# A change to a kernel

A Trainium2 kernel in raw Bass. Each change is traced through the code before it is run; then its result is given, and at the end why.

## The inputs

From the reference program:

~~~python
D_MODEL = 1024
BATCH = 1
SEQ = 1024
DEPTH = 1
N_HEADS = 8
HEAD_DIM = 64
ATT_WIDTH = N_HEADS * HEAD_DIM
PATTERNS = ((128, 1), (512, 4), (2048, 16))
SSM_GROUPS = 16
SSM_GROUP_CH = 16
SSM_WIDTH = SSM_GROUPS * SSM_GROUP_CH
SSM_STATE = 64
D_FF = 2048
CONV_W = 3
IN_WIDTH = 3 * ATT_WIDTH + SSM_WIDTH + 2 * D_MODEL
EPS = 1e-6
NEG_INF = -1e30
CHUNK = 128
A_GROUPS = 8
A_WIDTH = 512
A_HEAD = A_WIDTH // A_GROUPS
B_WIDTH = 512
CONV_WIDTH = 3
C_WIDTH = 512
POOL_WINDOWS = (2, 4, 8, 16)
C_GROUP = C_WIDTH // len(POOL_WINDOWS)
IN_TOTAL = 3 * A_WIDTH + 4 * B_WIDTH + 2 * C_WIDTH + 3 * D_MODEL
RMS_EPS = 1e-6
LN_EPS = 1e-5
_first_inputs = second_inputs
_narrow_inputs = second_inputs
_drawn_inputs = setup_inputs
def setup_inputs(seed=0):
    out = dict(first_inputs(seed))
    for name, value in second_inputs(seed + 1).items():
        if name != "x":
            out[name + "_2"] = value
    return out
def setup_inputs(seed=0):
    import zlib
    import numpy as np
    out = dict(_drawn_inputs(seed))
    spreads = {}
    factors = {'g_mix': 8.0,
     'b_gate': 8.0,
     'a_re': 64.0,
     'a_im': 46.8,
     'log_dt': 55.544,
     'b_re': 64.0,
     'b_im': 57.88,
     'c_re': 64.0,
     'c_im': 58.752,
     'b_glu': 8.0,
     'g_ffn': 5.034,
     'b_conv': 7.328}
    for name, (base, spread) in spreads.items():
        noise = np.random.default_rng([zlib.crc32(name.encode()), seed]).standard_normal(out[name].shape)
        drawn = base * np.exp(spread * noise) if base else spread * noise
        out[name] = __import__('jax').numpy.asarray(drawn.astype(out[name].dtype))
    for name, factor in factors.items():
        out[name] = (out[name] * factor).astype(out[name].dtype)
    return out
~~~

## The kernel

This version passes the check below. Parts that the changes do not touch are left out, as marked.

~~~python
from contextlib import ExitStack, contextmanager
import numpy as np
import concourse.bass as bass
from concourse import mybir
ACT = mybir.ActivationFunctionType
ALU = mybir.AluOpType
F32 = mybir.dt.float32
F32R = mybir.dt.float32r
P = 128
T = 1024
D = 1024
KD = D // P
HALF = 512
NB = 256
HEADS, HD = 8, 64
# ... lines 16 to 28 left out
QB = T // P
# ... lines 30 to 35 left out
N_V2, N_A, N_GA, N_B, N_GB, N_C, N_GC, N_WO, N_END = 55, 57, 61, 69, 77, 85, 89, 97, 101
# ... lines 37 to 42 left out
def units_before(n):
    return 2 * n if n <= N_PROJ else 30 + 4 * (n - N_PROJ) if n <= N_OUT else 2 * n + 8
# ... lines 45 to 47 left out
def places(rows):
    at, out = 0, {}
    for name, n in rows.items():
        out[name] = at
        at += n
    return out, at
# ... lines 54 to 59 stand in the diff
class Steps:
    def __init__(self, eng, sem):
        self.eng, self.sem, self.base, self.n = eng, sem, 0, 0
    def __call__(self, ins):
        ins.then_inc(self.sem, 1)
        self.n += 1
        self.eng.wait_ge(self.sem, self.base + self.n)
    @contextmanager
    def loop(self, trips, per):
        start = self.base + self.n
        with self.eng.Fori(0, trips) as i:
# ... lines 71 to 74 left out
def constants():
# ... lines 76 to 82 left out
    bias = np.float32(delta)[None] * slopes[:, None, None] + np.float32(log8)[None]
    inv = np.stack([1.0 / np.minimum(np.arange(1, 17), w) for w in WINDOWS])
    return dict(
        k_ident=np.eye(P, dtype=np.float32),
        k_bias=np.ascontiguousarray(bias, np.float32),
        k_inv=np.ascontiguousarray(np.broadcast_to(inv[None], (P, 4, 16)), np.float32),
    )
def build(nc, a, out):
    ctx = ExitStack()
    with ctx:
        base = -(-nc.sbuf_base // 32) * 32
        kib = 1024
        def at(name, shape, offset, dt=F32):
            return nc.alloc_sbuf_tensor_at(name, shape, dt, offset=base + offset)
        fence = ctx.enter_context(nc.sbuf_tensor("fence", [P, (nc.sbuf_top - base) // 4], F32))
        act_h = at("act_h", [P, KD, T], 0, F32R)
        act_l = at("act_l", [P, KD, T], 32 * kib, F32R)
        w_h = at("w_h", [P, 2, KD, NB], 64 * kib, F32R)
        w_l = at("w_l", [P, 2, KD, NB], 80 * kib, F32R)
        in2_h = at("in2_h", [P, 4, T], 96 * kib, F32R)
        in2_l = at("in2_l", [P, 4, T], 112 * kib, F32R)
        raw = at("raw", [P, 2, KD, NB], 128 * kib)
# ... lines 105 to 111 left out
        ident = keep("ident", [P, P])
# ... lines 113 to 116 left out
        eps_rms = keep("eps_rms", [P, 1])
# ... lines 118 to 138 left out
        bn = keep("bn", [P, QB, 6])
        bn_mv = keep("bn_mv", [P, QB, 2])
        ln_rstd = keep("ln_rstd", [P, QB])
        assert spot[0] <= 160 * kib, spot[0] / kib
        x_tok = at("x_tok", [P, QB, D], 96 * kib)
# ... lines 144 to 148 left out
        ada_w = at("ada_w", [P, N_ADA_EARLY, KD, NB], 0)
        sq = at("sq", [P, 2, T], 192 * kib)
        diag = at("diag", [P, QB, P], 192 * kib)
        diag_a = at("diag_a", [P, 2, QB // 2, P], 120 * kib)
        diag_b = at("diag_b", [P, 2, QB // 2, P], 200 * kib)
        acc = at("acc", [P, T], 203 * kib)
        acc2 = at("acc2", [P, 2, T], 56 * kib)
        stat = at("stat", [P, 6, QB], 207 * kib)
# ... lines 157 to 178 left out
        v_st = at("v_st", [P, 2, QB, P], 120 * kib)
        bias = at("bias", [P, 2, T], 146 * kib + 512)
        ada_lo = at("ada_lo", [P, KD // 2, NB], 154 * kib + 512)
        ada_hi = at("ada_hi", [P, KD // 2, NB], 200 * kib)
# ... lines 183 to 187 left out
        ada_part = at("ada_part", [P, 2, NB], 182 * kib)
        o_tok = at("o_tok", [P, QB, ATT], 184 * kib)
# ... lines 190 to 204 left out
        vg = at("vg", [P, QB, W2], 160 * kib)
        a_u = at("a_u", [P, 2, T], 176 * kib)
        a_z = at("a_z", [P, 2, T], 184 * kib)
        a_s = at("a_s", [P, T], 192 * kib)
        merged = at("merged", [P, KD, T], 160 * kib)
        br = at("br", [P, 2, T], 192 * kib)
        br2 = at("br2", [P, T], 200 * kib)
        pool_in = [br[:, 1, :], br2[:]]
# ... lines 213 to 220 stand in the diff
        STAGED = 5
        def prob_of(t):
            return (prob_short if t % 2 else prob_long)[:, t // 2 % 2, :]
        def prob_t_of(t):
            return pt_short if t % 2 else pt_long
        ps = ctx.enter_context(nc.psum_tensor("ps", [P, 4, T], F32))
# ... lines 227 to 230 left out
        v_d = nc.dram_tensor("v_scratch", [QB, P, ATT], F32).ap()
# ... lines 232 to 236 left out
        names = """vec_in const_in late_in g_row_in dve act colt colt_read c_ready consts_ready tr
# ... lines 238 to 243 left out
            pool_done cz_read cp_ready ch_ready sa_ready pa_read sb_ready pb_read mb_ready sc_ready pc_read
            mc_ready m2_high m2_ready s5_in mod2_ready passed
            ln_var ln_std ch_done y_ready otr2 ostd orow""".split()
# ... lines 247 to 252 left out
        h_back, x2_back, row_out = pair("h_back"), pair("x2_back"), pair("row_out")
        x_in, dt_in = pair("x_in", QB // 2), ctx.enter_context(nc.semaphore("dt_in"))
# ... lines 255 to 258 left out
        def col_a(name, j=0, n=1):
            return cols_a[:, at_a[name] + j:at_a[name] + j + n]
        def col_b(name, j=0, n=1):
            return cols_b[:, at_b[name] + j:at_b[name] + j + n]
        def weights(name, col, n=NB, row=0, k=KD):
            w = a[name][0]
# ... lines 265 to 270 stand in the diff
            sp.dma_start(ident[:], a["k_ident"]).then_inc(s["const_in"], 16)
            for t in range(0, QB, 2):
                sp.dma_start(x_tok[:, t:t + 2, :], a["x"][0].rearrange("(t p) d -> p t d", p=P)[:, t:t + 2, :])\
                  .then_inc(x_in[t // 2], 16)
            for t, rr in enumerate((ROWS_A, ROWS_B)):
                for name, r0 in places(rr)[0].items():
# ... lines 277 to 281 left out
            def ada_pair(i):
                for b in (2 * i, 2 * i + 1):
                    sp.dma_start(ada_w[:, b, :, :], weights("w_ada", bass.ds(b * NB, NB))).then_inc(ada0_in[i], 16)
            def first(k, col):
                sp.dma_start(raw[:, k, :, :], weights("w_in", bass.ds(col, NB))).then_inc(w_in_[k], 16)
# ... lines 287 to 291 left out
            sp.wait_ge(s["h_ready"], QB)
            sp.dma_start(h_d.rearrange("c p t -> p c t"), h_t[:]).then_inc(s["h_out"], 16)
            for m, name in enumerate(("b_re", "b_im")):
                sp.dma_start(b_in[:, m], a[name][0].rearrange("(t g) n c -> (g n) t c", g=2)).then_inc(s["s5_in"], 16)
            for m, name in enumerate(("c_re", "c_im")):
# ... lines 297 to 302 left out
            def load(n, k, name, col, row=0, kc=KD):
                sp.wait_ge(s["w_split"], n - 1)
                sp.sem_inc(s["passed"], 1)
                sp.dma_start(raw[:, k, 0:kc, :],
                             weights(name, bass.ds(col, NB), row=row, k=kc)).then_inc(w_in_[k], 16)
            def load_qkv(m):
                load(N_QKV + m, (N_QKV + m) % 2, "w_in", m * NB)
            def load_gate(m):
                load(N_GATE + m, (N_GATE + m) % 2, "w_in", 3 * ATT + SSM + m * NB)
# ... lines 312 to 352 left out
            def head(h):
                e, row = h % 2, slice(HD * (h % 2), HD * (h % 2) + HD)
                for half in range(2):
                    dst = slice(HD * half, HD * half + HD)
                    sp.dma_start(q2[dst, e, :].bitcast(F32), qk_d[h // 2, row, :]).then_inc(head_in[e], 16)
                    sp.dma_start(k_ll[dst, e, :].bitcast(F32), qk_d[KA + h // 2, row, :]).then_inc(head_in[e], 16)
            def head_bias(h):
                sp.dma_start(bias[:, h % 2, :], a["k_bias"][h]).then_inc(bias_in[h % 2], 16)
# ... lines 361 to 363 left out
            def ada(b, half):
                sp.dma_start((ada_hi if half else ada_lo)[:],
                             weights("w_ada", bass.ds((N_ADA_EARLY + b) * NB, NB), row=half * D // 2, k=KD // 2))\
                  .then_inc(ada_in[half], 16)
            def proj(j):
# ... lines 369 to 371 left out
                sp.dma_start(raw[:, n % 2, 0:KA, :],
                             weights("w_proj_att", bass.ds(j * NB, NB), k=KA)).then_inc(w_in_[n % 2], 16)
                sp.dma_start(raw[:, n % 2, KA:KA + 2, :],
                             weights("w_proj_ssm", bass.ds(j * NB, NB), k=2)).then_inc(ws_in[n % 2], 16)
# ... lines 376 to 446 left out
            load(N_OUT + 1, 0, "w_out", NB)
            sp.wait_ge(s["h_out"], 16)
            sp.wait_ge(s["gemm"], units_before(N_OUT))
# ... lines 450 to 453 left out
            for k in range(2):
                load(N_OUT + 2 + k, 1 - k, "w_out", (2 + k) * NB)
            with sp.Fori(0, 4) as q:
                for p in range(2):
                    for k in range(2):
                        load(8 * q + N_FFN + 2 * p + k, 1 - k, "w_up", q * 512 + (k * FF + p * NB))
                for p in range(2):
                    for k in range(2):
# ... lines 462 to 465 left out
                        sp.dma_start(raw[:, 1 - k, 0:4, :],
                                     wd[:, bass.ds(q * 4, 4), (2 * p + k) * NB:(2 * p + k + 1) * NB])\
# ... lines 468 to 481 left out
            def gate2(n0, g, name):
                with sp.Fori(0, 4) as j:
                    load(2 * j + n0, 1, "w_in_2", j * NB + (GATE2 + g * D))
                    load(2 * j + n0 + 1, 0, name, j * NB, kc=K2)
            pair2(N_V2, IN2["v"] * W2, IN2["v"] * W2 + NB)
            for p in range(2):
                pair2(N_A + 2 * p, IN2["u"] * W2 + p * NB, IN2["za"] * W2 + p * NB)
# ... lines 489 to 493 left out
            for p in range(2):
                pair2(N_B + 4 * p, IN2["xb"] * W2 + p * NB, IN2["cg"] * W2 + p * NB)
                pair2(N_B + 4 * p + 2, IN2["bg"] * W2 + p * NB, IN2["zb"] * W2 + p * NB)
            gate2(N_GB, 1, "w_pb_2")
            for p in range(2):
                pair2(N_C + 2 * p, IN2["xc"] * W2 + p * NB, IN2["zc"] * W2 + p * NB)
            gate2(N_GC, 2, "w_pc_2")
            pair_wo = [(N_WO, 1), (N_WO + 1, 0)]
            for n, k in pair_wo:
                load(n, k, "w_o_2", (n - N_WO) * NB)
            sp.wait_ge(s["m2_ready"], KD)
            for half in range(2):
                sp.dma_start(y_t[:, 4 * half:4 * half + 4, :], x2_d[4 * half:4 * half + 4].rearrange("c p t -> p c t"))\
                  .then_inc(x2_back[half], 16)
            sp.dma_start(g_row[:], a["final_g_2"].partition_broadcast(P)).then_inc(s["g_row_in"], 16)
# ... lines 509 to 515 stand in the diff
        @block.gpsimd
        def _(pool):
            nc.gpsimd.memset(ones[:], 1.0).then_inc(s["consts_ready"], 1)
            nc.gpsimd.memset(eps_rms[:], RMS_EPS).then_inc(s["consts_ready"], 1)
            nc.gpsimd.memset(eps_sq[:], RMS_EPS * RMS_EPS).then_inc(s["consts_ready"], 1)
            def split(n, k, landed, before=None, kc=KD, landed_ssm=None):
# ... lines 522 to 528 left out
                for half, done in enumerate((s["w_half"], s["w_split"])):
                    c = slice(half * kc // 2, (half + 1) * kc // 2)
                    nc.gpsimd.tensor_scalar(w_h[:, k, c, :], src[:, c, :], 1.0, None, ALU.mult).then_inc(s["w_high"], 1)
                    pool.wait_ge(s["w_high"], 2 * n + half + 1)
                    nc.gpsimd.tensor_tensor(w_l[:, k, c, :], src[:, c, :],
                                            w_h[:, k, c, :].bitcast(F32), ALU.subtract).then_inc(done, 1)
            def single(n, kc=KD, landed_ssm=None):
                split(n, n % 2, 16 * (n // 2 + 1), units_before(n - 1) if n >= 2 else None, kc, landed_ssm)
            def pairs(n0, trips, kcs=(KD, KD)):
                m = len(kcs)
                with pool.Fori(0, trips) as i:
                    for k, kc in enumerate(kcs):
                        n = n0 + k
                        split(i * m + n, n % 2, i * (8 * m) + 16 * (n // 2 + 1),
                              i * (2 * m) + units_before(n - 1), kc)
            stage_step = Steps(pool, s["staged"])
            def stage(h):
                e = h % 2
                own, other = slice(0, HD), slice(HD, P)
# ... lines 548 to 574 left out
            split(N_A, N_A % 2, 16 * (N_A // 2 + 1), units_before(N_V2) + 3)
# ... lines 576 to 586 left out
            pairs(N_WO, 2)
        @block.tensor
        def _(pe):
            def product_half(dst, k, cg, kc, high, low, th, kw=0, rest=None, each=None, base=0, after={}):
                tok = slice(HALF * th, HALF * th + HALF)
                for c in range(kc):
                    if rest is not None and c == kc // 2:
                        split_done(rest)
                    if each is not None:
                        pe.wait_ge(each, base + c + 1)
                    for p, (w, x) in enumerate(((w_h, high), (w_h, low), (w_l, high))):
# ... lines 598 to 602 left out
            def product(dst, k, cg, kc, high, low, kw=0, rest=None, each=None):
                for th in range(2):
                    last = product_half(dst, k, cg, kc, high, low, th, kw, None if th else rest, None if th else each)
                return last
            def product_pair(slots, k, kc, high, low, ready, base=0, split=None):
                for c in range(kc):
                    if split is not None and c == 0:
                        pe.wait_ge(s["w_half"], split + 1)
                    if split is not None and c == kc // 2:
                        split_done(split)
                    pe.wait_ge(ready, base + (c + 1))
                    for cg in range(2):
                        for th in range(2):
                            tok = slice(HALF * th, HALF * th + HALF)
                            for p, (w, x) in enumerate(((w_h, high), (w_h, low), (w_l, high))):
                                last = nc.tensor.matmul(slot(slots[cg])[:, tok], w[:, k, c, P * cg:P * cg + P], x[:, c, tok],
                                                        start=(c == 0 and p == 0), stop=(c == kc - 1 and p == 2),
                                                        skip_group_check=True)
                        if c == kc - 1:
                            last.then_inc(s["gemm"], 1)
            def rows_chunk(dst, k, t0, t, c):
                tok = slice((t0 + t) * P, (t0 + t + 1) * P)
                for p, (w, x) in enumerate(((w_h, act_h), (w_h, act_l), (w_l, act_h))):
                    last = nc.tensor.matmul(dst[:, NB * t:NB * t + NB], x[:, c, tok], w[:, k, c, :],
# ... lines 627 to 634 left out
            def split_done(n):
                pe.wait_ge(s["w_split"], n + 1)
            def qkv_unit(j):
# ... lines 638 to 640 left out
                elif j % 2 == 0:
                    split_done(n)
                for th in range(2):
                    pe.wait_ge(s["qkv_read"], AHEAD + (2 * j + th - 1 if j else 0))
                    if j < 2 * KA:
                        last = product_half(slot(0), n % 2, j % 2, KD, act_h, act_l, th, rest=None if j or th else n)
# ... lines 647 to 725 left out
            pe.wait_ge(s["h_ready"], QB)
            nc.tensor.transpose(slot(3)[:, 0:P], rows[:, 0, :], ident[:])
            nc.tensor.transpose(slot(3)[:, P:P + n_b], rows[0:n_b, 1, :], ident[0:n_b, 0:n_b]).then_inc(s["colt"], 1)
# ... lines 729 to 881 left out
            for j in range(KA):
                split_done(N_PROJ + j)
                for cg in range(2):
# ... lines 885 to 888 left out
                    product(slot(2 * cg + 1), (N_PROJ + j) % 2, cg, 2, ys_h, ys_l, kw=KA).then_inc(s["gemm"], 1)
                    first = s["ot_ready"] if j == 0 and cg == 0 else None
                    product(slot(2 * cg), (N_PROJ + j) % 2, cg, KA, o_h, o_l, each=first).then_inc(s["gemm"], 1)
# ... lines 892 to 896 left out
            for cg in range(2):
                product(slot(2 + cg), 0, cg, KD, act_h, act_l).then_inc(s["gemm"], 1)
# ... lines 899 to 910 left out
            def up_first(i, off):
# ... lines 912 to 918 left out
                for cg in range(2):
                    product(slot(2 + cg), 0, cg, KD, act_h, act_l).then_inc(s["gemm"], 1)
            def up_second(i, off):
                def at_q(m, k):
                    return k + m * off if i is None else i * m + (k + m * off)
                for b in range(2):
                    split_done(at_q(8, N_FFN + 2 + b))
                    for cg in range(2):
                        pe.wait_ge(s["v_read"] if b else s["a_read"], at_q(4, cg + 1))
                        product(slot(2 * b + cg), 1 - b, cg, KD, act_h, act_l).then_inc(s["gemm"], 1)
            def down(i, off, end):
# ... lines 930 to 934 left out
                for u in range(2, end):
# ... lines 936 to 939 left out
                    product(slot(u % 4), 1 - (u // 2) % 2, u % 2, 4, in2_h, in2_l).then_inc(s["gemm"], 1)
# ... lines 941 to 947 left out
            product_half(slot(0), 1, 0, KD, act_h, act_l, 1, each=s["u_ready"], base=U_FFN + KD).then_inc(s["gemm"], 1)
            product_half(slot(1), 1, 1, KD, act_h, act_l, 1).then_inc(s["gemm"], 1)
            product_half(slot(2), 0, 0, KD, act_h, act_l, 1).then_inc(s["gemm"], 1)
            product(slot(3), 0, 1, KD, act_h, act_l).then_inc(s["gemm"], 1)
# ... lines 952 to 965 left out
            for th in range(2):
                for u in range(4, KD):
# ... lines 968 to 972 left out
                    product_half(slot(u % 4), 1 - (u // 2) % 2, u % 2, 4, in2_h, in2_l, th,
                                 rest=None if th or u % 2 else n).then_inc(s["gemm"] if th else s["first_half"], 1)
# ... lines 975 to 978 left out
            def rows_of(h, b, t):
                return ps[:, h + t // 2 * 2, HALF * (t % 2) + NB * b:HALF * (t % 2) + NB * b + NB]
            def rows_tile(h, b, t, c):
                tok = slice((4 * h + t) * P, (4 * h + t + 1) * P)
                for p, (w, x) in enumerate(((w_h, act_h), (w_h, act_l), (w_l, act_h))):
# ... lines 984 to 988 left out
            for c in range(KD):
                if c == KD // 2:
                    split_done(N_V2)
# ... lines 992 to 999 left out
            split_done(N_V2 + 1)
# ... lines 1001 to 1019 left out
            for p in range(2):
                for b in range(2):
                    split_done(N_A + 2 * p + b)
                    for cg in range(2):
# ... lines 1024 to 1029 left out
                        product(slot(cg), 1 - b, cg, KD, act_h, act_l).then_inc(s["gemm"], 1)
                        if p == 0 and b == 0 and cg == 0:
                            pe.wait_ge(s["v2_read"], 4)
                            for g in range(8):
                                last = nc.tensor.transpose(slot(2)[:, P * g:P * g + P], ws_tok[:, P * g:P * g + P], ident[:])
# ... lines 1035 to 1037 left out
                for cg in range(2):
                    if p:
                        pe.wait_ge(s["sg_read"], cg + 1)
                    for g in range(2):
                        grp = 2 * (2 * p + cg) + g
                        for t in range(QB):
# ... lines 1044 to 1047 left out
            def gate_loop(n0, ready, gate_read, p_read, free, gates=0):
                pe.wait_ge(free, 4)
                with pe.Fori(0, 2) as j:
                    for i in range(4):
# ... lines 1052 to 1056 left out
                        for cg in range(2):
                            pe.wait_ge(p_read if b else gate_read, AHEAD + 4 * j + 2 * (i // 2))
                            if b:
                                product(slot(2 - gates + cg), 0, cg, K2, in2_h, in2_l, rest=None if cg else n).then_inc(s["gemm"], 1)
                            else:
                                product(slot(gates + cg), 1, cg, KD, act_h, act_l, rest=None if cg else n).then_inc(s["gemm"], 1)
            gate_loop(N_GA, s["a_ready"], s["sa_ready"], s["pa_read"], s["az_read"])
            pe.wait_ge(s["sa_ready"], AHEAD + KD)
            for p in range(2):
                for b, before in enumerate((s["bg_read"], s["bz_read"])):
                    split_done(N_B + 4 * p + b)
                    if p == 0 and b:
                        pe.wait_ge(s["pa_read"], AHEAD + KD)
                    for cg in range(2):
                        if p:
                            pe.wait_ge(before, cg + 1)
                        product(slot(2 * b + cg), 1 - b, cg, KD, act_h, act_l).then_inc(s["gemm"], 1)
                for b, free in enumerate((s["xb_read"], s["bc_read"])):
                    split_done(N_B + 4 * p + 2 + b)
                    for cg in range(2):
                        pe.wait_ge(free, 2 * p + cg + 1)
                        product(slot(2 * b + cg), 1 - b, cg, KD, act_h, act_l).then_inc(s["gemm"], 1)
            gate_loop(N_GB, s["b_ready"], s["sb_ready"], s["pb_read"], s["bg_read"])
            pe.wait_ge(s["sb_ready"], AHEAD + KD)
            for p in range(2):
                for b in range(2):
                    split_done(N_C + 2 * p + b)
                    if p == 0 and b:
                        pe.wait_ge(s["pb_read"], AHEAD + KD)
                    for cg in range(2):
                        if p:
                            pe.wait_ge(s["cz_read"] if b else s["cp_ready"], cg + 1)
                        product(slot(2 * b + cg), 1 - b, cg, KD, act_h, act_l).then_inc(s["gemm"], 1)
                for cg in range(2):
                    c = 2 * p + cg
                    pe.wait_ge(s["pooled"], c + 1)
                    for th in range(2):
                        tok = slice(HALF * th, HALF * th + HALF)
                        last = nc.tensor.matmul(slot(cg)[:, tok], w_pool[:, c, :], pool_in[c % 2][:, tok],
                                                start=True, stop=True)
# ... lines 1097 to 1118 stand in the diff
            step = Steps(act, s["act"])
            for t in range(QB):
                act.wait_ge(x_in[t // 2], 16)
                step(A.activation(sq[:, t % 2, :], x_tok[:, t, :], ACT.Square, accum_out=stat[:, 2, t:t + 1]))
            act.wait_ge(s["colt_read"], 1)
            A.activation(c_act[:], col_a("c", 0, KD), ACT.Silu).then_inc(s["c_ready"], 1)
            act.wait_ge(dt_in, 16)
            for g in range(2):
                own = slice(NSTATE * g, NSTATE * g + NSTATE)
# ... lines 1128 to 1130 left out
            for i in range(LOGC + 1):
                step(A.activation(mag[:, :, i], par[:, 2, :], ACT.Exp, scale=float(2**i)))
# ... lines 1133 to 1136 left out
            A.activation(stat[:, 0, :], stat[:, 2, :], ACT.Sqrt, scale=1.0 / D, bias=eps_rms[:]).then_inc(s["std_ready"], 1)
            def root(sums, th, src, row=0):
                act.wait_ge(s["sums_ready"], sums)
                A.activation(stat[:, row, 4 * th:4 * th + 4], src, ACT.Sqrt, scale=1.0 / D, bias=eps_rms[:])\
                 .then_inc(s["std_ready"], 1)
            def root_table():
                A.activation(stat[:, 5, 0:1], eps_rms[:], ACT.Sqrt)
            def norm_high(before, tok, buf, shift, after={}):
                for c in range(KD):
                    act.wait_ge(s["t_ready"], before + c + 1)
                    A.activation(act_h[:, c, tok], buf(c % 2), ACT.Identity, bias=shift(c) if shift else 0.0)\
# ... lines 1148 to 1150 left out
            def row(i):
                act.wait_ge(s["ada_row"], i + 1)
                A.activation(ada_w[0:1, 2 * i:2 * i + 2, 0, :],
                             slot(i // 2)[0:1, HALF * (i % 2):HALF * (i % 2) + 2 * NB].rearrange("p (b n) -> p b n", b=2),
                             ACT.Copy).then_inc(s["row_copied"], 1)
            for i in range(ROWS):
                row(i)
            act.wait_ge(s["mod_ready"], 1)
            norm_high(0, slice(0, T), lambda i: nrm[:, i, :], lambda c: mod[:, c:c + 1])
# ... lines 1160 to 1165 left out
            def qkv(j):
# ... lines 1167 to 1169 left out
                for th in range(2):
                    tok = slice(HALF * th, HALF * th + HALF)
                    if th:
                        act.wait_ge(s["gemm"], units_before(N_QKV) + j + 1)
# ... lines 1174 to 1179 left out
                else:
                    b, h = j // 2 - KA, j % 2
                    act.dma_start(v_d[4 * h:4 * h + 4, :, NB * b:NB * b + NB].rearrange("t p n -> p t n"),
# ... lines 1183 to 1202 left out
            def glu():
                for o in range(2):
                    act.wait_ge(s["s5_pe"], S5_PE["glu_done"] + o)
                    A.activation(sig[:, o, :], slot(2 + o), ACT.Sigmoid, bias=col_a("b_glu", o)).then_inc(s["s5_act"], 1)
# ... lines 1207 to 1216 left out
            def softmax(t):
# ... lines 1218 to 1221 left out
                A.activation(prob_of(t)[:, 0:n], prob_of(t)[:, 0:n], ACT.Exp, scale=-1.0,
                             bias=neg_max[:, t % 4:t % 4 + 1], accum_out=den[:, t % 4:t % 4 + 1])\
                 .then_inc(s["p_ready"], 1)
            def transposed(t):
# ... lines 1226 to 1232 left out
                keys = slice(HALF if qb >= 4 else 0, (qb + 1) * P)
                A.activation(prob_t_of(t)[:, keys], slot(2)[:, keys], ACT.Copy)\
                 .then_inc(s["ptc1"] if qb >= 4 else s["ptshort"], 1)
            def gate_logits(g):
# ... lines 1237 to 1239 left out
                if th:
                    act.wait_ge(s["gemm"], units_before(N_GATE) + j + 1)
                else:
                    act.wait_ge(s["first_half"], HALF_GATE + j + 1)
                A.activation(gate_st[:, g % 2, :], slot(1)[:, HALF:T], ACT.Identity, bias=col_a("b_gate", j))\
# ... lines 1245 to 1276 left out
            for c in range(KD):
                act.wait_ge(s["mix_ready"], c + 1)
                A.activation(act_h[:, c, :], mix[:, 0, :], ACT.Copy).then_inc(s["mh_ready"], 1)
                if c + 2 < KD:
                    gate_sigmoid(c + 2)
            def square(c, th=None):
# ... lines 1283 to 1287 left out
                A.activation(dst, h_t[:, c, tok], ACT.Square).then_inc(s["sq_ready"], 1)
# ... lines 1289 to 1302 left out
            base_f = units_before(N_FFN)
            with act.Fori(0, 4) as q:
                for p in range(2):
                    for cg in range(2):
# ... lines 1307 to 1312 left out
                        A.activation(conv[:, cg, :], slot(cg), ACT.Identity,
                                     scale=cols_b[:, bass.ds(4 * q + (at_b["w_conv"] + c), 1)],
                                     bias=cols_a[:, bass.ds(4 * q + (at_a["b_conv"] + c), 1)]).then_inc(s["acc_ready"], 1)
# ... lines 1316 to 1323 left out
            def square2(c, th=None):
                tok = slice(0, T) if th is None else slice(HALF * th, HALF * th + HALF)
# ... lines 1326 to 1329 left out
                A.activation(dst, h_t[:, c, tok], ACT.Square).then_inc(s["sq_ready"], 1)
            def roots(th):
                cols = slice(4 * th, 4 * th + 4)
                for m, (row, eps) in enumerate(((0, eps_sq), (3, eps_rms))):
                    act.wait_ge(s["ms2_ready"], 2 * th + 2)
                    A.activation(stat[:, row, cols], stat[:, 2 if m else 0, cols], ACT.Sqrt, scale=1.0 / D, bias=eps[:])\
# ... lines 1336 to 1349 left out
            norm_high(U_IN2, slice(0, HALF), lambda i: first_buf[i], None,
                      {1: lambda: square2(6, 1), 3: lambda: square2(7, 1)})
            roots(1)
            norm_high(U_IN2 + KD, slice(HALF, T), lambda i: second_buf[i], None,
# ... lines 1354 to 1359 left out
            for h in range(2):
                for m in range(2):
                    act.wait_ge(s["gemm"], units_before(N_V2) + 2 * h + 2)
# ... lines 1363 to 1365 left out
            A.activation(ln_rstd[:], ln_rstd[:], ACT.Sqrt).then_inc(s["ln_std"], 1)
            act.wait_ge(x2_out[1], 16)
            base_a = units_before(N_A)
# ... lines 1369 to 1381 left out
            def gates2(n0, done, ready, gates=0):
                with act.Fori(0, 4) as j:
                    for cg in range(2):
                        act.wait_ge(s["gemm"], 4 * j + units_before(n0) + cg + 1)
# ... lines 1386 to 1390 left out
            base_b = units_before(N_B)
# ... lines 1392 to 1407 left out
            base_c = units_before(N_C)
# ... lines 1409 to 1426 left out
                    act.wait_ge(s["cp_ready"], c + 1)
                    A.activation(in2_h[:, c, :], br[:, cg, :], ACT.Copy).then_inc(s["ch_ready"], 1)
            act.wait_ge(s["ch_done"], K2)
            gates2(N_GC, s["mc_ready"], s["sc_ready"], gates=2)
            for c in range(KD):
                act.wait_ge(s["mc_ready"], AHEAD + c + 1)
# ... lines 1433 to 1440 stand in the diff
            v = nc.vector
            step = Steps(dve, s["dve"])
            for t in range(QB):
                dve.wait_ge(s["tr"], t + 1)
                v.tensor_copy(h_t[:, :, P * t:P * t + P], slot(t % 4).rearrange("p (c t) -> p c t", c=KD)).then_inc(s["h_ready"], 1)
            dve.wait_ge(s["colt"], 1)
# ... lines 1447 to 1451 left out
            angles, turns, rest, comp = (prep[:, i, :, :] for i in range(4))
# ... lines 1453 to 1459 left out
            step(v.scalar_tensor_tensor(rest, turns, -TWO_PI_PARTS[0], angles, ALU.mult, ALU.add))
            for part in TWO_PI_PARTS[1:]:
                step(v.scalar_tensor_tensor(rest, turns, -part, rest, ALU.mult, ALU.add))
            step(v.tensor_scalar(rest, rest, 3.1415925, -3.1415925, ALU.min, ALU.max))
            step(v.scalar_tensor_tensor(comp, rest, -1.0, rest, ALU.mult, ALU.min))
            v.tensor_scalar(comp, comp, np.pi / 2, None, ALU.add).then_inc(s["s5_dve"], 1)
            dve.wait_ge(s["s5_act"], S5_ACT["turn_ready"])
            for m, ab in enumerate((abr, abi)):
# ... lines 1468 to 1473 left out
            step(v.reciprocal(rcp, den_))
# ... lines 1475 to 1494 left out
            def on_diagonal(d, x):
                n = x.shape[1]
                v.tensor_tensor(d, ident[:].unsqueeze(1).to_broadcast([P, n, P]),
                                x.unsqueeze(2).to_broadcast([P, n, P]), ALU.mult).then_inc(s["diag_ready"], 1)
            def one_over_root(count, cols=slice(0, QB)):
                dve.wait_ge(s["std_ready"], count)
                step(v.reciprocal(stat[:, 1, cols], stat[:, 0, cols]))
            def norm(before, tok, buf, g, shift, rstd, after={}):
# ... lines 1503 to 1507 left out
                for c in range(KD):
                    dve.wait_ge(s["hi_ready"], before + c + 1)
                    high = act_h[:, c, tok].bitcast(F32)
                    if shift is None:
                        ins = v.tensor_tensor(act_l[:, c, tok], buf(c % 2), high, ALU.subtract)
                    else:
                        ins = v.scalar_tensor_tensor(act_l[:, c, tok], buf(c % 2), shift(c), high, ALU.add, ALU.subtract)
# ... lines 1515 to 1525 left out
            def doubled(table, n, by):
# ... lines 1527 to 1529 left out
                for m, op in enumerate((ALU.subtract, ALU.add)):
# ... lines 1531 to 1545 left out
            norm(0, slice(0, T), lambda i: nrm[:, i, :], gain[:, 0], lambda c: mod[:, c:c + 1], slot(3))
# ... lines 1547 to 1554 left out
            for m, (x, y, op) in enumerate(((0, 1, ALU.subtract), (1, 0, ALU.add))):
# ... lines 1556 to 1567 left out
            for m, (x, y, op) in enumerate(((0, 1, ALU.subtract), (1, 0, ALU.add))):
# ... lines 1569 to 1623 left out
            def smallest(t):
# ... lines 1625 to 1635 left out
                v.tensor_tensor_reduce(out=prob_of(t)[:, 0:n], in0=slot(t % 2)[:, 0:n],
                                       in1=bias[:, h % 2, T - n:T], scale=-0.125, scalar=3e38,
                                       op0=ALU.add, op1=ALU.min,
                                       accum_out=neg_max[:, t % 4:t % 4 + 1]).then_inc(s["sm_ready"], 1)
# ... lines 1640 to 1707 left out
            with step.loop(2, 4) as i:
                for b in range(2):
                    for cg in range(2):
                        c = 2 * b + cg
                        dve.wait_ge(s["gate_sig"], 4 * i + c + 1)
                        dve.wait_ge(s["gemm"], 8 * i + units_before(N_PROJ) + 4 * b + 2 * cg + 2)
# ... lines 1714 to 1723 left out
            def residual(c, th=None):
# ... lines 1725 to 1728 left out
                else:
                    dve.wait_ge(s["gemm"], units_before(N_OUT) + c + 1)
# ... lines 1731 to 1859 left out
            norm(U_IN2, slice(0, HALF), lambda i: first_buf[i], gain2, None, slot(1)[:, 0:HALF],
# ... lines 1861 to 1865 left out
            norm(U_IN2 + KD, slice(HALF, T), lambda i: second_buf[i], gain2, None, slot(3)[:, HALF:T])
# ... lines 1867 to 1869 left out
            for t in range(QB):
# ... lines 1871 to 1874 left out
            step(v.reciprocal(ln_rstd[:], ln_rstd[:]))
            dve.wait_ge(s["late_in"], 16 * 13)
            for t in range(QB):
# ... lines 1878 to 1881 left out
                if t < QB - 1:
# ... lines 1883 to 1887 left out
            for c in range(K2):
# ... lines 1889 to 1892 left out
                v.tensor_tensor(a_s[:].rearrange("p (n t) -> p n t", t=P), slot(2 + cg).rearrange("p (n t) -> p n t", t=P),
                                bs_row[:, c:c + 1, :].to_broadcast([P, QB, P]), ALU.add).then_inc(s["sg_read"], 1)
# ... lines 1895 to 1901 left out
            def gated(n0, sig, p_read, done, add, trips=4, p=2):
                with step.loop(trips, 0) as j:
                    for cg in range(2):
                        m = merged[:, bass.ds(2 * j + cg, 1), :].rearrange("p a n -> p (a n)")
                        dve.wait_ge(sig, AHEAD + 2 * j + cg + 1)
                        dve.wait_ge(s["gemm"], 4 * j + units_before(n0 + 1) + cg + 1)
# ... lines 1908 to 1917 left out
            base_b = units_before(N_B)
# ... lines 1919 to 1974 left out
            gated(N_GC, s["sc_ready"], s["pc_read"], s["mc_ready"], True, 3, p=0)
            def merged_low(c):
                dve.wait_ge(s["m2_high"], c + 1)
                v.tensor_tensor(act_l[:, c, :], merged[:, c, :], act_h[:, c, :].bitcast(F32), ALU.subtract)\
                 .then_inc(s["m2_ready"], 1)
            for c in range(KD - 2):
                merged_low(c)
            for c in (KD - 2, KD - 1):
                cg = c % 2
                dve.wait_ge(s["sc_ready"], AHEAD + c + 1)
                dve.wait_ge(s["gemm"], units_before(N_WO) - 1 + cg)
                v.tensor_tensor(br[:, cg, :], br[:, cg, :], slot(cg), ALU.mult).then_inc(s["pc_read"], 1)
                dve.wait_ge(s["pc_read"], AHEAD + c + 1)
# ... lines 1988 to 2004 stand in the diff
    from concourse.bass_utils import run_bass_kernel_spmd
    nc = bacc.Bacc("TRN2", target_bir_lowering=False, num_devices=1)
    arrays, aps = {}, {}
    for name, value in {**inputs, **constants()}.items():
        value = np.ascontiguousarray(value)
        arrays[f"in_{name}"] = value
        aps[name] = nc.dram_tensor(f"in_{name}", value.shape, mybir.dt.from_np(value.dtype), kind="ExternalInput").ap()
    out = nc.dram_tensor("out", (1, T, D), F32, kind="ExternalOutput").ap()
    build(nc, aps, out)
    return run_bass_kernel_spmd(nc, [arrays], core_ids=[0]).results[0]["out"]
~~~

## The check

Each version is built for the chip and then run in the instruction-level simulator with its race detector on. The run must end, and the outputs must be finite and agree with the reference within bounds. A version can fail by a data race, a semaphore race, a deadlock, NaN or inf, wrong values, a read of memory that it has not written, or a refusal by the build. The simulator fills memory that was never written with NaN and refuses most reads of bytes that still belong to an earlier tile. The race detector takes semaphore waits and drains, with what follows from them, as order. Queue order serves between TensorE's matmuls and transposes, except in the row-tile case below; on another engine it does not order a compute instruction's write after an earlier compute instruction's read, whatever the distance. It also counts as data races, when nothing orders them, two engines on one PSUM bank and 32-partition quadrant, reads included; two matmuls from different row tiles of one tiling mode into one bank and quadrant; and two Pool instructions in which different Q7 cores both read or both write the same 16 partitions, the cores being counted from each operand's start partition. A wait on an engine's compute instruction covers its earlier compute instructions. Most reads of SBUF or PSUM bytes last written under another tensor's name are refused, padding included.

## Change 1, to the kernel above

~~~diff
--- before.py
+++ after.py
@@ -54,6 +54,7 @@
 AHEAD = 3
 HALF_QKV, HALF_GATE, HALF_OUT, HALF_DOWN = 0, 12, 28, 32
 SQ_DOWN = 11
+LAST_C = 6
 U_FFN, U_IN2 = 8, 24
 RAISED = """gate_read qkv_read o_ready proj_read out_read down_read y_ready pv f_ready pa_read
     pb_read pc_read mb_ready mc_ready sa_ready sb_ready sc_ready pt0 sm_ready""".split()
@@ -213,8 +214,8 @@
         y_t = at("y_t", [P, KD, T], 160 * kib)
         o_row = at("o_row", [P, 2, D], 192 * kib)
         g_row = at("g_row", [P, D], 200 * kib)
-        o_sq = at("o_sq", [P, D], 64 * kib)
-        o_ssq = at("o_ssq", [P, 3, QB], 68 * kib)
+        o_sq = at("o_sq", [P, LAST_C * P], 96 * kib)
+        o_ssq = at("o_ssq", [P, 5, QB], 104 * kib)
         tiles = [(h, qb) for h in range(HEADS) for long in range(QB - 1, QB // 2 - 1, -1) for qb in (long, QB - 1 - long)]
         NT = len(tiles)
         NH = QB
@@ -265,6 +266,8 @@
             return w[row:row + k * P, :].rearrange("(k p) n -> p k n", p=P)[:, :, col]
         def slot(i):
             return ps[:, i, :]
+        def last_of(t):
+            return slot(2 + t % 4 // 2)[:, HALF * (t % 2):HALF * (t % 2) + NB]
         block = ctx.enter_context(nc.Block())
         @block.sync
         def _(sp):
@@ -509,7 +512,7 @@
             for n, k in pair_wo:
                 load(n + 2, k, "w_o_2", (n + 2 - N_WO) * NB)
             for t in range(QB):
-                sp.wait_ge(s["orow"], t + 1)
+                sp.wait_ge(s["orow"], 2 * t + 2)
                 sp.dma_start(out[0, t * P:(t + 1) * P, :], o_row[:, t % 2, :]).then_inc(row_out[t % 2], 16)
             for k in range(2):
                 sp.wait_ge(row_out[k], 16 * QB // 2)
@@ -1097,22 +1100,40 @@
                     last.then_inc(s["pool_done"], 1)
             gate_loop(N_GC, s["ch_done"], s["sc_ready"], s["pc_read"], s["cz_read"], gates=2)
             pe.wait_ge(s["sc_ready"], AHEAD + KD)
-            with pe.Fori(0, 2) as i:
-                pe.wait_ge(s["y_ready"], 4 * i + (AHEAD - 2))
-                split_done(2 * i + N_WO)
-                product_pair((2, 3), 1, KD, act_h, act_l, s["m2_ready"])
-                split_done(2 * i + N_WO + 1)
-                pe.wait_ge(s["pc_read"], AHEAD + KD)
-                pe.wait_ge(s["y_ready"], 4 * i + AHEAD)
-                for cg in range(2):
-                    product(slot(cg), 0, cg, KD, act_h, act_l).then_inc(s["gemm"], 1)
-            pe.wait_ge(s["y_ready"], AHEAD + KD)
-            for t in range(QB):
-                if t >= 4:
-                    pe.wait_ge(s["orow"], t - 3)
+            pe.wait_ge(s["y_ready"], AHEAD - 2)
+            split_done(N_WO)
+            product_pair((2, 3), 1, KD, act_h, act_l, s["m2_ready"])
+            split_done(N_WO + 1)
+            pe.wait_ge(s["pc_read"], AHEAD + KD)
+            for cg in range(2):
+                product(slot(cg), 0, cg, KD, act_h, act_l).then_inc(s["gemm"], 1)
+            split_done(N_WO + 2)
+            for cg in range(2):
+                pe.wait_ge(s["y_ready"], AHEAD + cg + 1)
+                product(slot(2 + cg), 1, cg, KD, act_h, act_l).then_inc(s["gemm"], 1)
+            def last_columns(t):
+                pe.wait_ge(s["y_ready"], AHEAD + (5 if t < 2 else 6 if t < 4 else LAST_C + t - 3))
                 for c in range(KD):
-                    last = nc.tensor.transpose(slot(t % 4)[:, P * c:P * c + P], y_t[:, c, P * t:P * t + P], ident[:])
+                    tok = slice(t * P, (t + 1) * P)
+                    for p, (w, x) in enumerate(((w_h, act_h), (w_h, act_l), (w_l, act_h))):
+                        last = nc.tensor.matmul(last_of(t), x[:, c, tok], w[:, 0, c, :],
+                                                start=(c == 0 and p == 0), stop=(c == KD - 1 and p == 2))
+                last.then_inc(s["gemm"], 1)
+            def to_rows(t):
+                if t == 0:
+                    pe.wait_ge(s["y_ready"], AHEAD + LAST_C)
+                    pe.wait_ge(x2_back[1], 16)
+                if t >= 2:
+                    pe.wait_ge(s["orow"], 2 * (t - 1))
+                for c in range(KD):
+                    last = nc.tensor.transpose(slot(t % 2)[:, P * c:P * c + P], y_t[:, c, P * t:P * t + P], ident[:])
                 last.then_inc(s["otr2"], 1)
+            split_done(N_WO + 3)
+            for t in range(QB - 1):
+                last_columns(t)
+                to_rows(t)
+            to_rows(QB - 1)
+            last_columns(QB - 1)
         @block.scalar
         def _(act):
             A = nc.scalar
@@ -1433,8 +1454,11 @@
                 A.activation(act_h[:, c, :], merged[:, c, :], ACT.Copy).then_inc(s["m2_high"], 1)
             for t in range(QB):
                 act.wait_ge(s["otr2"], t + 1)
-                step(A.activation(o_sq[:], slot(t % 4), ACT.Square, accum_out=o_ssq[:, 0, t:t + 1]))
-                A.activation(o_ssq[:, 1, t:t + 1], o_ssq[:, 0, t:t + 1], ACT.Sqrt, scale=1.0 / D, bias=eps_rms[:])\
+                step(A.activation(o_sq[:], slot(t % 2)[:, 0:LAST_C * P], ACT.Square, accum_out=o_ssq[:, 0, t:t + 1]))
+                step(A.activation(o_ssq[:, 1, t:t + 1], o_ssq[:, 0, t:t + 1], ACT.Identity, scale=1.0 / D, bias=eps_rms[:]))
+                act.wait_ge(s["y_ready"], AHEAD + LAST_C + t + 1)
+                step(A.activation(o_sq[:, 0:NB], o_row[:, t % 2, LAST_C * P:D], ACT.Square, accum_out=o_ssq[:, 2, t:t + 1]))
+                A.activation(o_ssq[:, 3, t:t + 1], o_ssq[:, 2, t:t + 1], ACT.Sqrt, scale=1.0 / D, bias=o_ssq[:, 1, t:t + 1])\
                  .then_inc(s["ostd"], 1)
         @block.vector
         def _(dve):
@@ -1988,17 +2012,25 @@
                 v.tensor_tensor(merged[:, c, :], merged[:, c, :], br[:, cg, :], ALU.add).then_inc(s["mc_ready"], 1)
             for c in (KD - 2, KD - 1):
                 merged_low(c)
-            for c in range(KD):
+            for c in range(LAST_C):
                 dve.wait_ge(x2_back[c // 4], 16)
                 dve.wait_ge(s["gemm"], units_before(N_WO) + c + 1)
                 v.tensor_tensor(y_t[:, c, :], y_t[:, c, :], slot((c + 2) % 4), ALU.add).then_inc(s["y_ready"], 1)
             dve.wait_ge(s["g_row_in"], 16)
             for t in range(QB):
-                dve.wait_ge(s["ostd"], t + 1)
-                step(v.reciprocal(o_ssq[:, 2, t:t + 1], o_ssq[:, 1, t:t + 1]))
+                most, rest = slice(0, LAST_C * P), slice(LAST_C * P, D)
+                row = o_row[:, t % 2, :]
                 if t >= 2:
                     dve.wait_ge(row_out[t % 2], 16 * (t // 2))
-                v.scalar_tensor_tensor(o_row[:, t % 2, :], slot(t % 4), o_ssq[:, 2, t:t + 1], g_row[:],
+                dve.wait_ge(s["gemm"], units_before(N_WO) + LAST_C + t + 1)
+                dve.wait_ge(s["otr2"], t + 1)
+                step(v.tensor_copy(row[:, rest], last_of(t)))
+                v.tensor_tensor(row[:, rest], row[:, rest], slot(t % 2)[:, rest], ALU.add).then_inc(s["y_ready"], 1)
+                dve.wait_ge(s["ostd"], t + 1)
+                step(v.reciprocal(o_ssq[:, 4, t:t + 1], o_ssq[:, 3, t:t + 1]))
+                v.scalar_tensor_tensor(row[:, rest], row[:, rest], o_ssq[:, 4, t:t + 1], g_row[:, rest],
+                                       ALU.mult, ALU.mult).then_inc(s["orow"], 1)
+                v.scalar_tensor_tensor(row[:, most], slot(t % 2)[:, most], o_ssq[:, 4, t:t + 1], g_row[:, most],
                                        ALU.mult, ALU.mult).then_inc(s["orow"], 1)
 def kernel(**inputs):
     import concourse.bacc as bacc
~~~

### Trace

**1. The diff, hunk by hunk.**
- Adds `LAST_C = 6`.
- `o_sq` becomes [P, 768] at 96 KiB; `o_ssq` becomes [P, 5, 8] at 104 KiB.
- New `last_of(t)`: 256 columns of slot 2 or 3.
- SP: the wait on `orow` becomes `2 * t + 2`.
- PE: the `Fori` over `w_o_2` is unrolled into 6 units on `gemm`; new `last_columns` (24 matmuls into `last_of(t)`, `gemm` +1) and `to_rows` (8 transposes into `slot(t % 2)`, `otr2` +1); the last tile runs them in swapped order.
- ACT: the square is split into PSUM columns 0:768 and `o_row` columns 768:1024, with a new wait on `y_ready`.
- DVE: the `y_t` loop runs 6 trips; per tile a copy, an add (`y_ready` +1), a reciprocal, two scalings (`orow` +1 each).

**2. Banks.** `ps` is [P, 4, 1024] fp32, 4 KiB a slot, so slot i is banks 2i and 2i+1. `t % 4 // 2` is 0, 0, 1, 1, so `last_of` for t = 0..3 is bank 4, 5, 6, 7, columns 0:256 of each, and again for t = 4..7. Each output is 1 KiB inside one bank, with one group open per bank.

**3. SBUF moves.** `o_sq` takes 3072 B at 96 KiB, inside `in2_h` chunk 0; `o_ssq` takes 160 B at 104 KiB, inside chunk 2. The last readers of `in2_h` are the matmuls of `gate_loop(N_GC, ...)`. ACT's first write follows `act.wait_ge(s["otr2"], 1)`, raised by a later PE instruction, which covers those matmuls. Rows 0 to 4 of `o_ssq` are each written before their read, with `step` or `ostd` between.

**4. Counts on `gemm`.** `units_before(97) = 2 * 97 + 8 = 202`, given that N_OUT lies below N_FFN and N_V2. The pair gives 203, 204 (slots 2, 3), then 205, 206 (slots 0, 1), then 207, 208 (slots 2, 3). DVE reads `slot((c + 2) % 4)` = 2, 3, 0, 1, 2, 3 at `gemm` 203..208, which agrees. `last_columns(t)` gives 209 + t, and DVE waits for 202 + 6 + t + 1 = 209 + t. All increments come from PE.

**5. Counts on `y_ready`.** It is in `RAISED`; the raising lines are left out, and the old wait `AHEAD + KD` after 8 increments fits a start of 3. Chunk c gives 4 + c, up to 9; tile t's add gives 10 + t.
- Third block: slot 2 waits for 4, slot 3 for 5, the reads of chunks 0 and 1.
- `last_columns(0)`, `(1)` wait for 8: chunk 4, the reader of slot 2, is done.
- t = 2, 3 wait for 9: chunk 5, the reader of slot 3, is done.
- t = 4 waits for 3 + 6 + 1 = 10, the add of tile 0, which follows the copy out of bank 4. t = 7 waits for 13, tile 3, bank 7.
- `to_rows(0)` waits for 9, covering the reads of slots 0 and 1 and the writes of `y_t` chunks 0..5.
- The dropped wait `4 * i + AHEAD` was 3 at i = 0, met from the start; `pc_read` guards slots 0 and 1.

**6. Values.** Block N_WO + 3 = 100 is loaded with k = 0 (`pair_wo` second entry, n + 2), columns 768:1024, and the matmul reads `w[:, 0, c, :]` after `split_done(100)`. `y_t` chunks 6 and 7 still hold the residual, and `pe.wait_ge(x2_back[1], 16)` orders their load. The transpose puts them at columns 768:1024, and the add joins them to the product. The root is sqrt(rest/D + most/D + eps), the full mean square. The add takes one PSUM tensor, as does each scaling.

**7. Deadlock?** PE order is lc0, tr0, ..., lc6, tr6, tr7, lc7. tr7 needs `orow` ≥ 12 (tile 5 finished); lc7 needs 13 on `y_ready` (tile 3). DVE tile 7 needs `gemm` 216 and `otr2` 8, both reachable. ACT tile t needs 10 + t on `y_ready`, which DVE gives before it waits on `ostd`. No cycle forms.

**8. `orow` and reuse.** Two increments per tile, both from DVE. `to_rows(2)` waits for 2 (tile 0 finished), `to_rows(7)` for 12 (tile 5, slot 1). ACT's read of the slot is covered through `ostd`. SP waits for 2t + 2. The copy into `o_row` for t ≥ 2 follows `row_out[t % 2]` ≥ 16·(t // 2), so the store of tile t − 2 has landed. The in-place scaling of `row[:, rest]` follows `ostd`, which covers ACT's square of it and, through `y_ready`, the add.

**9. Two readers of `slot(t % 2)`: can they meet in a bank?** For t = 0, slot 0 is bank 0 (columns 0:512) and bank 1 (columns 512:1024).
- ACT: `act.wait_ge(s["otr2"], t + 1)`, then `A.activation(o_sq[:], slot(t % 2)[:, 0:LAST_C * P], ACT.Square, ...)` reads columns 0:768, so banks 0 and 1, all 128 partitions.
- DVE: `dve.wait_ge(s["otr2"], t + 1)`, the copy, then `v.tensor_tensor(row[:, rest], row[:, rest], slot(t % 2)[:, rest], ALU.add)` reads columns 768:1024, bank 1, all 128 partitions.

Is the add ordered after the square? DVE's waits before it are `row_out`, `gemm`, `otr2` and its own `step`. For t = 0 none follows from ACT's square: `gemm` 209 and `otr2` 1 come from PE instructions that never waited on it. The wait on `ostd` stands after the add.

Is the square ordered after the add? `act.wait_ge(s["y_ready"], AHEAD + LAST_C + t + 1)` stands after the square and the Identity, not before them.

The byte ranges are disjoint, but the Trainium skill, "PSUM — Partial Sum Buffer", states that two engines on one bank and quadrant collide, read against read and disjoint columns included. The check counts the same as a data race. Both reads are released by the same `otr2` value, and nothing orders them, at tile 0 (bank 1) and at every later tile (bank 3 for odd t).

**10. Remaining places.** The copy from `last_of(0)` reads bank 4 while lc1 writes bank 5, different banks. The later DVE read of `slot(t % 2)[:, most]` follows `ostd`. The new matmul has the operand roles of `rows_chunk`: fp32r stationary [128, 128], moving [128, 256], output in one bank.

**11. Weighing.** Counts, values and progress hold. The one fault is the unordered ScalarE and VectorE reads of bank 1 in step 9, absent order on every schedule and first met at t = 0. The forecast is a data race reported as a PSUM bank conflict.

Verdict before the run: it fails with a data race (chance of passing: 6 in 100).

### Result

The version failed with a data race.

~~~text
PsumBankConflict: PSUM bank conflict (core 0): DVE READ(ps) and the earlier Activation READ(ps) both use PSUM bank 1, partitions 0-31, and nothing orders them: the earlier instruction is Activation instruction #480 and engine DVE is only synchronized with Activation instructions through #479.
Prior Instruction I-12352 : ACT Activation wait:S[otr2]>=1 out=[dt.float32@o_sq_155_set:[[768, 128], [1, 768]], dt.float32@o_ssq_156_set:[[40, 128], [1, 1]]] in=[dt.float32@ps_set:[[4096, 128], [1, 768]], 0, 1, 0] func=ActivationFunctionType.Square  update:S[act]++1
Current Instruction I-14816 : DVE TensorTensor wait:S[dve]>=398 out=[dt.float32@o_row_153_set+768:[[2048, 128], [1, 256]]] in=[dt.float32@o_row_153_set+768:[[2048, 128], [1, 256]], dt.float32@ps_set+768:[[4096, 128], [1, 256]]] op=AluOpType.add  update:S[y_ready]++1
~~~

## Trying a fix

Step 9 found this fault. The DVE TensorTensor raising `y_ready` is the add at `ps` columns 768:1024; Activation #480, `wait:S[otr2]>=1`, is tile 0's 768-column square. Both read bank 1, with DVE synchronized only through #479. The add must follow the square, preserving the early square.

~~~diff
--- before.py
+++ after.py
@@ -1456,5 +1456,7 @@
                 act.wait_ge(s["otr2"], t + 1)
                 step(A.activation(o_sq[:], slot(t % 2)[:, 0:LAST_C * P], ACT.Square, accum_out=o_ssq[:, 0, t:t + 1]))
-                step(A.activation(o_ssq[:, 1, t:t + 1], o_ssq[:, 0, t:t + 1], ACT.Identity, scale=1.0 / D, bias=eps_rms[:]))
+                A.activation(o_ssq[:, 1, t:t + 1], o_ssq[:, 0, t:t + 1], ACT.Identity, scale=1.0 / D, bias=eps_rms[:])\
+                 .then_inc(s["ostd"], 1)
+                act.wait_ge(s["ostd"], 2 * t + 1)
                 act.wait_ge(s["y_ready"], AHEAD + LAST_C + t + 1)
                 step(A.activation(o_sq[:, 0:NB], o_row[:, t % 2, LAST_C * P:D], ACT.Square, accum_out=o_ssq[:, 2, t:t + 1]))
@@ -2026,6 +2028,7 @@
                 dve.wait_ge(s["otr2"], t + 1)
                 step(v.tensor_copy(row[:, rest], last_of(t)))
+                dve.wait_ge(s["ostd"], 2 * t + 1)
                 v.tensor_tensor(row[:, rest], row[:, rest], slot(t % 2)[:, rest], ALU.add).then_inc(s["y_ready"], 1)
-                dve.wait_ge(s["ostd"], t + 1)
+                dve.wait_ge(s["ostd"], 2 * t + 2)
                 step(v.reciprocal(o_ssq[:, 4, t:t + 1], o_ssq[:, 3, t:t + 1]))
                 v.scalar_tensor_tensor(row[:, rest], row[:, rest], o_ssq[:, 4, t:t + 1], g_row[:, rest],
~~~

The Identity follows the square through `step`, so `ostd` at 2t + 1 orders the add after the PSUM read. The root raises `ostd` to 2t + 2 for the reciprocal. ACT signals the odd count before it waits for `y_ready`, so no cycle forms, and its own wait protects row 1 of `o_ssq`. The main risks are a left-out use of `ostd` and a second fault that the bank conflict hid; the printed counts and other bank accesses agree. Chance of passing: 87 in 100.

The patched version passed the check.

The pass confirms the new order: the add waits for `ostd` at 2t + 1, which follows the square. Counts, progress and values also held in the simulator. The patch cures the fault and keeps the early square and the split columns. The add also waits for the Identity, slightly more than the bank needs. The forecast's feared left-out use of `ostd` did not show. A simulator pass settles nothing about the chip.

## Why change 1 failed

The rule that decides the case comes from the check and from the Trainium skill, "PSUM — Partial Sum Buffer": two engines on one bank and quadrant collide, read against read and disjoint columns included, with status 1004 and mostly wrong data for the readers. A chip would be harmed too whenever the two reads overlap in time (not run). In the original kernel the DVE read of the slot came after `ostd`, which covered the square.

The trace in hindsight. Step 9 decided it, and the message names its pair and bank. One detail of step 6 is false: of the two scalings only that of `row[:, most]` takes a PSUM tensor, while that of `row[:, rest]` reads SBUF alone; no instruction takes two PSUM tensors, so nothing follows from it. Step 4 rested on the left-out value of N_OUT, marked there as given, and step 5 on the left-out lines that raise `y_ready`, with the start of 3 inferred there; neither bears on the fault. The first run stopped at tile 0. The patched version ran to the end and passed, which bears out the final values, the progress and the reuse waits with the added `ostd` waits in place. The bank 3 conflict for odd t was never reported on its own, but the same patched lines order that pair as well.

To carry over. When the columns of a PSUM slot are split between ScalarE and VectorE, map each range to its 512-column fp32 bank and check that a wait orders any two accesses that share a bank and quadrant, reads of disjoint columns included.
